# A change to a kernel

A Trainium2 kernel in Tile. Each change is traced through the code before it is run; then its result is given, and at the end why.

## The inputs

From the reference program:

~~~python
D_MODEL = 1024
BATCH = 1
SEQ = 256
DEPTH = 2
GRID_W = 64
CTX_LEN = 256
MIX_WIDTH = D_MODEL
GLA_WIDTH = MIX_WIDTH // 2
GLA_HEADS = 4
GLA_DV = GLA_WIDTH // GLA_HEADS
GLA_DK = GLA_DV // 2
GLA_KDIM = GLA_HEADS * GLA_DK
GLA_GATE_RANK = 16
GLA_GATE_NORM = 16.0
GLA_CHUNK = 64
NA_WIDTH = MIX_WIDTH - GLA_WIDTH
NA_HEADS = 8
NA_DH = NA_WIDTH // NA_HEADS
NA_WIN_H = 8
NA_WIN_W = 16
ROPE_BASE = 10000.0
D_FF = 11 * D_MODEL // 4
N_EXPERTS = 8
TOP_K = 2
D_FF_EXPERT = 7 * D_MODEL // 2
N_DENSE = (DEPTH + 1) // 2
N_MOE = DEPTH // 2
EPS = 1e-6
PROJ_SIZES = (GLA_KDIM, GLA_KDIM, GLA_WIDTH, GLA_WIDTH, 2 * GLA_GATE_RANK, NA_WIDTH, NA_WIDTH, NA_WIDTH)
PROJ_TOTAL = 2 * GLA_KDIM + 2 * GLA_WIDTH + 2 * GLA_GATE_RANK + 3 * NA_WIDTH
kernel_name = "hybrid_gla_natten_moe_dit"
_drawn_inputs = setup_inputs
def setup_inputs(seed: int = 0) -> dict:
    key = jax.random.key(seed)
    ks = jax.random.split(key, 24)
    nrm = lambda k, shape, scale: jax.random.normal(k, shape, jnp.float32) * scale
    D = D_MODEL
    return {
        "x": nrm(ks[0], (BATCH, SEQ, D), 1.0),
        "c": nrm(ks[1], (BATCH, D), 1.0),
        "ctx": nrm(ks[2], (BATCH, CTX_LEN, D), 1.0),
        "c_ctx": nrm(ks[3], (D,), 1.0),
        "w_ada": nrm(ks[4], (DEPTH, D, 6 * D), 0.5 * D ** -0.5),
        "b_ada": nrm(ks[5], (DEPTH, 6 * D), 0.02),
        "g_pre_mix": 1.0 + nrm(ks[6], (DEPTH, D), 0.02),
        "g_post_mix": 1.0 + nrm(ks[7], (DEPTH, D), 0.02),
        "g_pre_ffn": 1.0 + nrm(ks[8], (DEPTH, D), 0.02),
        "g_post_ffn": 1.0 + nrm(ks[9], (DEPTH, D), 0.02),
        "w_in": nrm(ks[10], (DEPTH, D, PROJ_TOTAL), D ** -0.5),
        "gla_w_gate": nrm(ks[11], (DEPTH, 2, GLA_GATE_RANK, GLA_KDIM), GLA_GATE_RANK ** -0.5),
        "gla_b_gate": nrm(ks[12], (DEPTH, 2, GLA_KDIM), 0.1),
        "gla_g_norm": 1.0 + nrm(ks[13], (DEPTH, GLA_DV), 0.02),
        "na_rpb": nrm(ks[14], (DEPTH, NA_HEADS, 2 * NA_WIN_H - 1, 2 * NA_WIN_W - 1), 0.1),
        "w_out": nrm(ks[15], (DEPTH, MIX_WIDTH, D), MIX_WIDTH ** -0.5),
        "ffn_w_gate": nrm(ks[16], (N_DENSE, D, D_FF), D ** -0.5),
        "ffn_w_up": nrm(ks[17], (N_DENSE, D, D_FF), D ** -0.5),
        "ffn_w_down": nrm(ks[18], (N_DENSE, D_FF, D), D_FF ** -0.5),
        "moe_w_router": nrm(ks[19], (N_MOE, D, N_EXPERTS), D ** -0.5),
        "moe_w_gate": nrm(ks[20], (N_MOE, N_EXPERTS, D, D_FF_EXPERT), D ** -0.5),
        "moe_w_up": nrm(ks[21], (N_MOE, N_EXPERTS, D, D_FF_EXPERT), D ** -0.5),
        "moe_w_down": nrm(ks[22], (N_MOE, N_EXPERTS, D_FF_EXPERT, D), D_FF_EXPERT ** -0.5),
    }
def setup_inputs(seed=0):
    import zlib
    import numpy as np
    out = dict(_drawn_inputs(seed))
    spreads = {}
    factors = {'g_post_mix': 2.848, 'na_rpb': 8.0, 'g_pre_ffn': 2.944, 'g_post_ffn': 8.0}
    for name, (base, spread) in spreads.items():
        noise = np.random.default_rng([zlib.crc32(name.encode()), seed]).standard_normal(out[name].shape)
        drawn = base * np.exp(spread * noise) if base else spread * noise
        out[name] = __import__('jax').numpy.asarray(drawn.astype(out[name].dtype))
    for name, factor in factors.items():
        out[name] = (out[name] * factor).astype(out[name].dtype)
    return out
~~~

## The kernel

This version passes the check below. Parts that the changes do not touch are left out, as marked.

~~~python
from contextlib import ExitStack
import numpy as np
import concourse.bass as bass
import concourse.tile as tile
from concourse import mybir
from concourse._compat import with_exitstack
F32 = mybir.dt.float32
F32R = mybir.dt.float32r
I32 = mybir.dt.int32
AF = mybir.ActivationFunctionType
ALU = mybir.AluOpType
AX = mybir.AxisListType
P = 128
D = 1024
KD = D // P
NT = 512
# ... lines 17 to 19 left out
NE = 8
# ... lines 21 to 26 left out
def make_consts():
    i = np.arange(P)
    s, c = i[:, None], i[None, :]
    same = (s // 64) == (c // 64)
    groups = {}
    def put(group, name, a):
        g = groups.setdefault(group, ([], {}))
        at = sum(x.shape[1] for x in g[0])
        a = np.asarray(a, np.float32)
        g[1][name] = (at, a.shape[1])
        g[0].append(a)
    put("base", "ident", np.eye(P))
# ... lines 39 to 41 left out
    put("base", "sel", sel)
    put("base", "one", np.ones((P, 1)))
    put("base", "eps", np.full((P, 1), EPS))
# ... lines 45 to 47 left out
            rot[d + 16, d] = -1.0
        else:
            rot[d - 16, d] = 1.0
    put("mix", "rot", rot)
    t = np.arange(256)
    row, col = (t // 64).astype(np.float32), (t % 64).astype(np.float32)
    inv = np.float32(10000.0) ** (-np.arange(16, dtype=np.float32) / np.float32(16))
    cos, sin = np.zeros((P, 256)), np.zeros((P, 256))
    for d in range(P):
        ang = (row if d % 64 < 32 else col) * inv[d % 16]
        cos[d], sin[d] = np.cos(ang), np.sin(ang)
    put("mix", "cos", cos)
    put("mix", "sin", sin)
    for nm, le, ref in (("F", s <= c, 32), ("B", s >= c, 31)):
        r = (c // 64) * 64 + ref
# ... lines 63 to 68 stand in the diff
    put("moe", "want", np.repeat(np.array([RANKS]), P, 0))
    return {k: (np.ascontiguousarray(np.concatenate(g[0], 1)), g[1]) for k, g in groups.items()}
CONSTS = make_consts()
AHEAD = 3
RANK_UNIT, GATHER_UNIT, ROOM_UNIT, IDS_UNIT = 3, 24, 72, 76
WHOLE_GATHER = 12
RING = 6
@with_exitstack
def kernel_body(ctx: ExitStack, tc: tile.TileContext, A: dict, out: bass.AP):
    nc = tc.nc
    NRAW, NSPL = 5, 3
    def sbuf(**kw):
        return tc.tile_pool(reuse_waits="tile", **kw)
    pers = ctx.enter_context(sbuf(name="pers", bufs=1))
    wp = ctx.enter_context(sbuf(name="wp", bufs=1))
# ... lines 84 to 93 left out
    def banks_of(wide, halves=False):
        class Scope:
            def __enter__(self):
# ... lines 97 to 99 left out
                n = self.held.enter_context(sbuf(name="ps", bufs=8 - 2 * wide, space=space)) if wide < 4 else None
                bank_pool.append((w, n))
            def __exit__(self, *a):
                bank_pool.pop()
                return self.held.__exit__(*a)
        return Scope()
    def ps():
        w, n = bank_pool[-1]
        if n is None:
            return w.tile([P, 1024], F32, tag="psw", name="psw")[:, 0:512]
        return n.tile([P, 512], F32, tag="ps", name="ps")
# ... lines 111 to 114 left out
    def load_consts(pool, group, later=False):
        arr, where = CONSTS[group]
        t = pool.tile([P, arr.shape[1]], F32, name="cst_" + group)
# ... lines 118 to 121 left out
        def get(name, lo=0, n=None):
            o, w = where[name]
            return t[:, o + lo:o + (w if n is None else lo + n)]
        return (get, load) if later else get
# ... lines 126 to 135 left out
    class Stream:
# ... lines 137 to 140 left out
        def load(self, n):
            for k in range(len(self.raw), min(n, len(self.jobs))):
                src, a = self.jobs[k][0]
                self.raw[k] = wraw(src() if callable(src) else src, a, *self.ring[0])
                self.ring.append(self.ring.pop(0))
# ... lines 146 to 154 left out
        def gen(self):
            for k, (_, fn) in enumerate(self.jobs):
                self.prime(k + 1 + self.ahead)
                yield from fn(*self.ready[k])
        def run(self):
            for _ in self.gen():
# ... lines 161 to 167 left out
    def weave(main, filler, each):
        due = 0.0
        for i, _ in enumerate(main):
# ... lines 171 to 174 left out
        for _ in filler:
# ... lines 176 to 181 left out
    def few(gen, n):
        for _ in range(n):
# ... lines 184 to 187 left out
    def rstd_of(pool, ss, n, inv):
# ... lines 189 to 191 left out
        nc.scalar.activation(y, ss, AF.Ln, scale=inv, bias=eps_col)
        nc.scalar.activation(y, y, AF.Exp, scale=-0.5)
        nc.vector.tensor_scalar(out=v, in0=ss, scalar1=-0.5 * inv, scalar2=-0.5 * EPS, op0=ALU.mult, op1=ALU.add)
# ... lines 195 to 199 left out
        nc.vector.scalar_tensor_tensor(out=y, in0=t, scalar=1.5, in1=y, op0=ALU.add, op1=ALU.mult)
# ... lines 201 to 219 left out
    nc.vector.tensor_copy(selbc, B_("sel").unsqueeze(2).to_broadcast([P, 2, P]))
    class Halves:
        def __init__(self, name):
            self.tags = [f"{name}{i}" for i in range(2)]
            self.tiles = [pers.tile([P, KD // 2, NT], F32R, tag=t, name=t) for t in self.tags]
        def __getitem__(self, at):
# ... lines 226 to 229 left out
            return self.tiles[i][p, lo if isinstance(k, int) else slice(lo, hi), t]
        def slots(self, r):
            return self.tiles[0].rearrange("p k t -> p (k t)")[:, r * D:(r + 1) * D].rearrange("p (k s) -> p k s", k=KD)
# ... lines 233 to 245 left out
    nc.vector.tensor_scalar(out=silu, in0=silu, scalar1=1.0, scalar2=None, op0=ALU.add)
# ... lines 247 to 252 left out
    def clear_rel(pool):
        far = pool.tile([P, 6 * 64], F32, name="far")
        nc.gpsimd.memset(far, -1e30)
        for l in range(2):
            nc.gpsimd.dma_start(relD[l].rearrange("h r q x c -> (r q) h (x c)"), far.unsqueeze(1).to_broadcast([P, 8, 6 * 64]))
# ... lines 258 to 268 left out
    def ada_rows(l, j, split=False):
        acc = ps()
        w = A["w_ada"][l]
        for half in range(2):
            raws = [wraw(kview(w, 2 * half + i, slice(j * 512, (j + 1) * 512)), 2) for i in range(2)]
            yield
            for g in range(4):
                nc.tensor.matmul(acc[32 * g:32 * g + 32, :], condS[:, 4 * half + g, :],
                                 raws[g // 2][:, g % 2 * 512:(g % 2 + 1) * 512], start=half == 0, stop=half == 1)
# ... lines 278 to 286 left out
    def ada_cols(l, js):
        def finish(j, rows):
            pc = ps()
# ... lines 290 to 292 left out
            nc.vector.tensor_reduce(out=o, in_=pc.rearrange("p (a g b) -> p a b g", a=4, g=4)[:, :, 0:2, :], axis=AX.X, op=ALU.add)
            nc.vector.tensor_tensor(out=o, in0=o, in1=bcol[:, l, 4 * j:4 * j + 4].unsqueeze(2).to_broadcast([P, 4, 2]), op=ALU.add)
        late = None
        for j in js:
            rows = yield from ada_rows(l, j)
            if late is not None:
# ... lines 299 to 303 left out
    def ada_wide(pool, groups):
        for l, js, conds, done in groups:
            combos = [(j, c) for j in js for c in conds]
            tiles = [pool.tile([P, D], F32, tag="t4", name="sums") for _ in range((len(combos) + 1) // 2)]
            acc = {jc: tiles[i // 2][:, i % 2 * 512:(i % 2 + 1) * 512] for i, jc in enumerate(combos)}
            for j in js:
                for u in range(4):
                    raw = wraw(kview(A["w_ada"][l], u, slice(j * 512, (j + 1) * 512)), 2)
                    yield
                    for kk in (2 * u, 2 * u + 1):
                        for c in conds:
# ... lines 315 to 317 left out
                            else:
                                nc.vector.scalar_tensor_tensor(out=o, in0=i_, scalar=s_, in1=o, op0=ALU.mult, op1=ALU.add)
            yield
            bank = ps()
            for i, jc in enumerate(combos):
                nc.tensor.matmul(bank[32 * i:32 * i + 32, :], ones, acc[jc], start=True, stop=True)
            yield from done(l, js, conds, bank)
    def wide_cols(l, js, conds, bank):
        rows = ad.pool.tile([P, 512], F32, tag="adarows", bufs=2, name="adarows")
        nc.scalar.activation(rows, bank, AF.Copy)
        yield
        pc = ps()
# ... lines 330 to 333 left out
        i_ = pc.rearrange("p (a j x) -> p j a x", a=4, j=n)[:, :, :, 0:33:32] if len(conds) == 2 else \
            pc.rearrange("p (a j x) -> p j a x", a=4, j=n)[:, :, :, 0:1].to_broadcast([P, n, 4, 2])
        b_ = bcol[:, l, 4 * js[0]:4 * js[0] + 4 * n].rearrange("p (j a) -> p j a", j=n)
        for q in range(n):
            nc.vector.tensor_tensor(out=o[:, q], in0=i_[:, q], in1=b_[:, q].unsqueeze(2).to_broadcast([P, 4, 2]), op=ALU.add)
        yield
    gate_rows = dp.tile([2, 512], F32, name="gate_rows")
    def wide_gate(l, js, conds, bank):
        bb, gb = (ad.pool.tile([P, 512], F32, tag=t, bufs=n, name=t) for t, n in (("bb", 2), ("gb", 1)))
        for i, j in enumerate(js):
            r = slice(32 * i, 32 * i + 32)
            nc.gpsimd.dma_start(bb[r], A["b_ada"][l:l + 1, j * 512:(j + 1) * 512].to_broadcast([32, 512]))
            nc.gpsimd.dma_start(gb[r], A["g_post"][2 + l:3 + l, i * 512:(i + 1) * 512].to_broadcast([32, 512]))
        yield
        rows = ad.pool.tile([P, 512], F32, tag="adarows", bufs=2, name="adarows")
        for t, i_ in ((bb, bank), (gb, rows)):
            nc.vector.tensor_tensor(out=rows[0:64], in0=i_[0:64], in1=t[0:64], op=ALU.add if t is bb else ALU.mult)
# ... lines 351 to 353 left out
    def load_gate(gt):
        gt[0] = gtb()
        nc.gpsimd.dma_start(gt[0], gate_rows.rearrange("a b -> (a b)").unsqueeze(0).to_broadcast([P, D]))
        yield
    scales = {}
    def ada_scale(l, which, k=slice(0, KD)):
# ... lines 360 to 364 left out
        nc.vector.scalar_tensor_tensor(out=sc[:, k, :], in0=modc[l][:, base + k.start:base + k.stop, :], scalar=1.0,
                                       in1=gpre[:, 2 * which + l, k].unsqueeze(2).to_broadcast([P, n, 2]),
                                       op0=ALU.add, op1=ALU.mult)
# ... lines 368 to 370 left out
    def ada_gate(l, which, conds, gt):
        for cnd in conds:
            gt[cnd] = gtb()
        for jj in range(2):
# ... lines 375 to 378 left out
            pin(nc.gpsimd.dma_start(bb, A["b_ada"][l:l + 1, j * 512:(j + 1) * 512].to_broadcast([P, 512])))
            gb = ad.pool.tile([P, 512], F32, tag="gb", bufs=1, name="gb")
            pin(nc.gpsimd.dma_start(gb, A["g_post"][2 * which + l:2 * which + l + 1, cols].to_broadcast([P, 512])))
            rows = yield from ada_rows(l, j, True)
            yield
            for cnd in conds:
                pb = ps()
# ... lines 386 to 388 left out
                nc.vector.tensor_tensor(out=o, in0=pb, in1=bb, op=ALU.add)
                nc.gpsimd.tensor_tensor(out=o, in0=o, in1=gb, op=ALU.mult)
            yield
    def norm_x(pool, x, sink=None, junk=None):
        ss = pool.tile([P, 1], F32, tag="n_ss", bufs=2, name="n_ss")
        xn = sink if sink is not None else pool.tile([P, D], F32, tag="t4", name="xn")
        if junk is None:
            junk = pool.tile([P, D], F32, tag="t4", name="junk") if sink is x else xn
        nc.scalar.activation(junk, x, AF.Square, accum_out=ss)
        y = rstd_of(pool, ss, 1, 1.0 / D)
# ... lines 399 to 401 left out
    def norm_T(h, tt, xn, sc, sh):
        cnd = tt // 2
        tok = slice(tt * P, (tt + 1) * P)
        for d4 in range(2):
            pt = ps()
# ... lines 407 to 409 left out
            for e in range(4):
# ... lines 411 to 413 left out
                if e % 2 == 0:
                    nc.vector.tensor_scalar(out=dst, in0=src, scalar1=sc[:, d, cnd:cnd + 1],
                                            scalar2=sh[:, d, cnd:cnd + 1], op0=ALU.mult, op1=ALU.add)
                else:
                    nc.scalar.activation(dst, src, AF.Identity, scale=sc[:, d, cnd:cnd + 1], bias=sh[:, d, cnd:cnd + 1])
            o = (slice(None), slice(4 * d4, 4 * d4 + 4), tok)
# ... lines 420 to 423 left out
    def proj_T(w, c0, nb, toks, after):
        a = 8 // nb
        banks = []
        def part(u, wr, wl, lo, hi):
            if not banks:
                banks.extend(ps() for _ in range(nb))
            for b in range(nb):
# ... lines 431 to 433 left out
                for i in range(a):
                    kk = a * u + i
                    s = slice(i * nb * P + b * P, i * nb * P + (b + 1) * P)
                    mm3(banks[b][:, t], wr[:, s], wl[:, s], HR[:, kk, t], HL[:, kk, t], kk == 0, kk == KD - 1)
                yield
        srcs = [(kview(w, u, slice(c0, c0 + nb * P), a * P), a) for u in range(nb)]
        return srcs, part, lambda: after(banks)
# ... lines 441 to 466 left out
    def proj_tok_jobs(w, c0, tts, lhs, nk, after, tail=0):
        banks = {}
        nu = nk // 2
        held = {}
        def mms(u, wr, wl, tt):
            for k2 in range(2):
# ... lines 473 to 475 left out
                mm3(banks[tt], lr, ll, wr[:, s], wl[:, s], kk == 0, kk == nk - 1)
        def job(u):
            def fn(wr, wl):
                if not banks:
                    banks.update({tt: ps() for tt in tts})
# ... lines 481 to 486 left out
                if u == nu - 1:
                    for tt in tts:
# ... lines 489 to 491 left out
                        after(tt, banks[tt])
# ... lines 493 to 495 left out
    def wide_jobs(w, tts, lhs, nk, after, tail, begin=None, apart=False):
        banks, held = {}, {}
        def mms(kk, wr, wl, tt, parts):
            lr, ll = parts
            t = slice(tt * P, (tt + 1) * P)
            for a_, b_ in ((lr, wr), (lr, wl), (ll, wr)):
                for half in range(2):
                    c = slice(half * 512, (half + 1) * 512)
                    o = banks[tt][half] if apart else banks[tt][:, c]
                    nc.tensor.matmul(o, a_[:, t], b_[:, c], start=kk == 0 and b_ is wr and a_ is lr,
                                     stop=kk == nk - 1 and a_ is ll)
        def job(kk):
            def fn(wr, wl):
                if not banks:
                    banks.update({tt: (ps_half(), ps_half()) if apart else ps2() for tt in tts})
# ... lines 511 to 517 left out
                if kk == nk - 1:
# ... lines 519 to 521 left out
                    for tt in tts:
                        for v in sorted(held):
                            mms(v, held[v][0], held[v][1], tt, held[v][2])
                            if side is not None:
                                next(side, None)
                            yield
                        side = after(tt, banks[tt])
                        yield
            return fn
        return [((w[kk * P:(kk + 1) * P, :].unsqueeze(1), 1), job(kk)) for kk in range(nk)]
    def h_lhs(kk, t):
        return HR[:, kk, t], HL[:, kk, t]
    def post(pool, gt, nxt, early=None):
        def after(tt, bank):
            u = pool.tile([P, D], F32, tag="t4", name="u")
            ss = pool.tile([P, 1], F32, tag="p_ss", bufs=2, name="p_ss")
            keep = keep_order if early and tt == 1 else (lambda ins: ins)
            keep(nc.scalar.activation(u, bank, AF.Square, accum_out=ss))
            keep(nc.vector.tensor_tensor(out=u, in0=bank, in1=gt[tt // 2], op=ALU.mult))
            if early and tt == 0:
                early()
            y = rstd_of(pool, ss, 1, 1.0 / D)
            nc.vector.scalar_tensor_tensor(out=xs[tt], in0=u, scalar=y, in1=xs[tt], op0=ALU.mult, op1=ALU.add)
            return nxt(pool, tt)
        return after
    def gla_parts(l, full, qtts, nq_tok, C, W, mx, gl, nv, o_sb):
        w = A["w_in"][l]
# ... lines 549 to 570 stand in the diff
            wg4 = ge.tile([P, 512], F32, name="wg4")
            nc.sync.dma_start(wg4, A["w_gate4"][l])
            bg = ge.tile([P, 512], F32, name="bg")
            nc.sync.dma_start(bg, A["b_gate"][l:l + 1, :].to_broadcast([P, 512]))
            gn = mx.tile([P, 1], F32, name="gn")
            nc.sync.dma_start(gn, A["g_norm"][l].rearrange("(p a) -> p a", a=1))
            nc.vector.tensor_scalar(out=gn, in0=gn, scalar1=0.5, scalar2=None, op0=ALU.mult)
            st.update(wlr=wlr, wg4=wg4, bg=bg, gn=gn)
        def low_rank(ge):
            plr = ps()
            for kk in range(KD):
                g = kk % 4
                for i, h in enumerate((HR, HL)):
                    nc.tensor.matmul(plr[32 * g:32 * g + 32, :], st["wlr"][:, kk, :], h[:, kk, :].bitcast(F32),
                                     start=kk < 4 and i == 0, stop=kk >= 4 and i == 1)
# ... lines 586 to 588 left out
        def gates(ge):
            gts = []
            yield
            for tt in range(4):
                pz = ps()
                nc.tensor.matmul(pz, st["lrT"][:, tt * P:(tt + 1) * P], st["wg4"], start=True, stop=True)
                z = xs[tt][:, 512:1024] if full else gl.tile([P, 512], F32, name=f"g{tt}")
                e = ge.tile([P, 512], F32, tag="e", bufs=2, name="e")
                nc.vector.tensor_tensor(out=z, in0=pz, in1=st["bg"], op=ALU.add)
# ... lines 598 to 604 left out
        def qk_after(banks):
            st["qT"] = gl.tile([P, 2, nq_tok], F32, name="qT")
            st["kT"] = gl.tile([P, 2, NT], F32, name="kT")
            for b in range(4):
                dst, hpi = (st["qT"], b) if b < 2 else (st["kT"], b - 2)
                n = nq_tok if b < 2 else NT
                if b % 2 == 0:
                    nc.scalar.activation(dst[:, hpi, :n], banks[b][:, :n], AF.Copy, scale=0.125 if b < 2 else 1.0)
                else:
                    nc.vector.tensor_scalar(out=dst[:, hpi, :n], in0=banks[b][:, :n], scalar1=0.125 if b < 2 else 1.0,
                                            scalar2=None, op0=ALU.mult)
        def rope(ge):
            yield
            for nm in ("kT", "qT"):
                dst = st[nm]
                pr = ps()
                for hpi in range(2):
                    nc.tensor.matmul(pr[:, hpi * 256:(hpi + 1) * 256], C("rot"), dst[:, hpi, 0:256], start=True, stop=True)
                rs = ge.tile([P, 2, 256], F32, tag="rope", bufs=1, name="rope")
                nc.vector.tensor_tensor(out=rs, in0=pr.rearrange("p (a t) -> p a t", a=2),
                                        in1=C("sin").unsqueeze(1).to_broadcast([P, 2, 256]), op=ALU.mult)
                lat = dst[:, :, 0:256]
                nc.vector.tensor_tensor(out=lat, in0=lat, in1=C("cos").unsqueeze(1).to_broadcast([P, 2, 256]), op=ALU.mult)
                nc.vector.tensor_tensor(out=lat, in0=lat, in1=rs, op=ALU.add)
                yield
        def v_after(tt, bank):
            nc.scalar.activation(v[tt], bank, AF.Copy)
        def nv_after(tt, bank):
            nc.scalar.activation(nv[tt], bank, AF.Copy)
        def core(gc):
            gts, qT, kT = st["g"], st["qT"], st["kT"]
            order = ([2, 3, 0, 1], [3, 2, 1, 0])
            items = [dict(step=s_, d=d, tt=order[d][s_], out=order[d][s_] in qtts) for s_ in range(4) for d in range(2)]
            obank, seen = {}, {}
            state = [None, None]
            def s0(it):
                g = gts[it["tt"]][:, it["d"] * 256:(it["d"] + 1) * 256]
                hi, lo = it["g"] = [gc.tile([P, 256], F32R, tag=nm, bufs=2, name=nm) for nm in ("ghi", "glo")]
# ... lines 643 to 645 left out
            def s1(it):
                d, tt = it["d"], it["tt"]
                nm = "FB"[d]
                tok = slice(tt * P, (tt + 1) * P)
                g = it["g"]
                pe = ps()
                for i in range(2):
                    nc.tensor.matmul(pe[:, 0:256], W("R" + nm), g[i], start=i == 0, stop=i == 1)
                for hpi in range(2):
                    nc.tensor.transpose(pe[:, 256 + hpi * P:256 + (hpi + 1) * P], kT[:, hpi, tok], ident)
                pb = ps()
                cols, n_, typed = W("T" + nm), 256, lambda ap: ap
                if not it["out"]:
                    first = P + (63 if d == 0 else 0)
                    cols, n_, typed = cols[:, first:first + 65:64].bitcast(F32), 2, lambda ap: ap.bitcast(F32)
                for hpi in range(2):
                    for i in range(2):
                        nc.tensor.matmul(pb[:, hpi * n_:(hpi + 1) * n_], typed(g[i][:, hpi * P:(hpi + 1) * P]), cols,
# ... lines 664 to 673 stand in the diff
                    it["dec"] = lambda hpi, c: E[:, hpi, c:c + 1]
                    return
                E = gc.tile([P, 2, 256], F32, tag="E", bufs=2, name="E")
                pbv = pb.rearrange("p (a t) -> p a t", a=2)
                nc.scalar.activation(E, pbv, AF.Exp)
                En = gc.tile([P, 2, P], F32, tag="ke", bufs=2, name="ke")
                nc.scalar.activation(En, pbv[:, :, 0:P], AF.Exp, scale=-1.0)
                Es = gc.tile([P, 2, 2], F32, tag="Es", bufs=3, name="Es")
# ... lines 682 to 724 stand in the diff
                for i in range(2):
                    cs = [(it, i if it["d"] == 0 else 1 - i) for it in pair]
                    for hpi in range(2):
# ... lines 728 to 763 stand in the diff
                if i + 1 < n:
                    s0(items[i + 1])
                if 0 <= i - 2 < n and i % 2:
                    s3(items[i - 3:i - 1])
                    yield
                if i < n:
                    s1(items[i])
                    yield
                if 0 <= i - 1 < n:
                    s2(items[i - 1])
                    yield
        def r_after(pool):
            def after(tt, bank):
                r = pool.tile([P, 512], F32, tag="r", bufs=2, name="r")
                nc.scalar.activation(r, bank, AF.Tanh, scale=0.5)
                nc.vector.scalar_tensor_tensor(out=r, in0=r, scalar=1.0, in1=bank, op0=ALU.add, op1=ALU.mult)
                nc.vector.tensor_tensor(out=o_sb[tt], in0=o_sb[tt], in1=r, op=ALU.mult)
# ... lines 781 to 783 left out
    def natt(l, full, C, first, nq, nk, nv, done):
        parts, lows = {}, {}
        def prep(b):
            pool = na if b % 2 else first[0].pool
            K2 = [pool.tile([P, NT], F32R, tag=f"K2{j}", bufs=1, name=f"K2{j}") for j in range(2)]
            Q2 = [pool.tile([P, nq.shape[2]], F32R, tag=f"Q2{j}", bufs=1, name=f"Q2{j}") for j in range(2)]
            if pool not in lows:
                lows[pool] = [pool.tile([P, nq.shape[2]], F32R, name=f"ql{j}") for j in range(2)]
# ... lines 792 to 809 left out
        def n1(it):
# ... lines 811 to 814 left out
            pS = ps()
            K2, Q2, ql = parts[b]
            tok = slice(cx * 256 + qt * P, cx * 256 + (qt + 1) * P)
            nc.tensor.matmul(pS[:, :n], Q2[j][:, tok], K2[j][:, NT - n:NT], start=True, stop=False)
            nc.tensor.matmul(pS[:, :n], ql[j][:, tok], K2[j][:, NT - n:NT], start=False, stop=True)
            if cx == int(full) and j == 1 and qt == 1 and b < 2:
                prep(b + 2)
            if not cx:
                nc.vector.tensor_tensor(out=pS[:, 0:256], in0=pS[:, 0:256],
                                        in1=Bt[b][:, j, 2 - 2 * qt:6 - 2 * qt, :].rearrange("p x c -> p (x c)"), op=ALU.add)
            nm = na.tile([P, 1], F32, tag="nm", bufs=5, name="nm")
            nc.vector.tensor_reduce(out=nm, in_=pS[:, :n], axis=AX.X, op=ALU.max, negate=True)
            pr = na.tile([P, 512], F32, tag="p", bufs=4, name="p")
            rs = na.tile([P, 1], F32, tag="rs", bufs=5, name="rs")
            nc.scalar.activation(pr[:, :n], pS[:, :n], AF.Exp, bias=nm, accum_out=rs)
# ... lines 830 to 835 left out
        def n2(it):
# ... lines 837 to 841 left out
            pt = ps()
# ... lines 843 to 846 left out
        def n3(it):
# ... lines 848 to 851 left out
            pts = [PTs.pop((b, cx, jj)) for jj in range(2)]
            bank = ps()
            for i, kb in enumerate(kbs):
                for jj in range(2):
                    h = 2 * b + jj
                    nc.tensor.matmul(bank[64 * jj:64 * jj + 64, 0:256], nv[kb][:, h * 64:(h + 1) * 64], pts[jj][:, i, :],
                                     start=i == 0, stop=i == len(kbs) - 1)
            done(b, cx, bank)
# ... lines 860 to 879 left out
    def mixer(l, fill_core, fill_na, out_w, qk=None, wx=None):
# ... lines 881 to 884 left out
        if full:
            o_sb = {tt: xs[tt][:, 0:512] for tt in range(4)}
        else:
            o_sb = {tt: xs[2][:, tt * 512:(tt + 1) * 512] for tt in range(2)}
        with banks_of(0), sbuf(name="mx", bufs=1) as mx:
            C, load_mix = load_consts(mx, "mix", later=True)
            arr, where = CONSTS["gla"]
            sums = mx.tile([P, arr.shape[1]], F32R, name="sums")
            def W(name, lo=0, n=None):
                o, w_ = where[name]
                return sums[:, o + lo:o + (w_ if n is None else lo + n)]
            def load_C():
                load_mix()
                raw = wp.tile([P, 1024], F32, tag="raw", bufs=NRAW, name="raw")
                nc.sync.dma_start(raw[:, :arr.shape[1]], A["c_gla"])
                nc.vector.tensor_copy(sums, raw[:, :arr.shape[1]])
# ... lines 901 to 906 left out
            def na_done(b, cx, bank):
                t = slice(cx * 256, cx * 256 + 256)
                nc.scalar.activation(HR[:, 4 + b, t], bank[:, 0:256], AF.Copy)
                nc.vector.tensor_tensor(out=HL[:, 4 + b, t], in0=bank[:, 0:256], in1=HR[:, 4 + b, t].bitcast(F32),
# ... lines 911 to 913 left out
            with sbuf(name="gl", bufs=1) as gl:
                G = gla_parts(l, full, qtts, nq_tok, C, W, mx, gl, nv, o_sb)
# ... lines 916 to 934 left out
                def nk_after(b0):
                    def after(banks):
                        for i in range(2):
                            nc.scalar.activation(nk[:, b0 + i, :], banks[i], AF.Copy)
                    return after
                def nq_after(b0):
                    def after(banks):
                        for i in range(2):
                            nc.scalar.activation(nq[:, b0 + i, :], banks[i][:, :nq_tok], AF.Copy, scale=0.125)
# ... lines 944 to 951 left out
                with sbuf(name="gc", bufs=1) as gc:
                    weave(G["core"](gc), chain(Stream(jobs).gen(), fill_core), 1)
                    na_prep(0)
                    sr.prime(3)
            def o_turn(tt):
                pt = ps()
                for b in range(4):
                    nc.tensor.transpose(pt[:, b * P:(b + 1) * P], o_sb[tt][:, b * P:(b + 1) * P], ident)
# ... lines 960 to 977 left out
    class Out:
# ... lines 979 to 989 left out
        def run(self, after, begin=log_tables):
# ... lines 991 to 994 left out
        def places(self):
            return [self.pool.tile([P, D], F32, tag="wl", bufs=KD - NSPL, name="hs") for _ in range(2)]
    NF = FF // P
    class Dense:
        def __init__(self, *first):
# ... lines 1000 to 1002 left out
            def keep(f0):
                def after(banks):
                    res[f0] = list(banks)
                return after
            def both(f0):
                def after(banks):
                    for b in range(2):
                        hid = self.hid[f0 + b]
                        nc.scalar.activation(hid, res[f0][b], AF.Silu)
                        nc.vector.tensor_tensor(out=hid, in0=hid, in1=banks[b], op=ALU.mult)
                return after
            specs = [[(wg, f0 * P, 2, [NT] * 2, keep(f0)), (wu, f0 * P, 2, [NT] * 2, both(f0))] for f0 in range(0, NF, 2)]
            self.head = Stream(halves_jobs(specs[0], *first))
# ... lines 1016 to 1042 left out
    NFB = FFE // 512
    class Router:
        def __init__(self, mo, mg, M, sc, sh):
            self.mo, self.mg, self.M = mo, mg, M
# ... lines 1047 to 1050 left out
            nc.vector.tensor_tensor(out=self.wsc[:, :, 0:NE], in0=wro, in1=sc[:, :, 0:1].to_broadcast([P, KD, NE]), op=ALU.mult)
            nc.vector.tensor_tensor(out=wro, in0=wro, in1=sh[:, :, 0:1].to_broadcast([P, KD, NE]), op=ALU.mult)
            wsh = mo.tile([P, NE], F32, name="wsh")
            nc.vector.tensor_reduce(out=wsh, in_=wro.rearrange("p k e -> p e k"), axis=AX.X, op=ALU.add)
            self.wsh = wsh
            self.ones = mo.tile([P, P], F32R, name="onesr")
            nc.vector.tensor_scalar(out=self.ones, in0=M("iota"), scalar1=0.0, scalar2=1.0, op0=ALU.mult, op1=ALU.add)
# ... lines 1058 to 1071 left out
        def norm_sq(self, tt, junk):
            self.ss = self.mo.tile([P, 1], F32, tag="n_ss", bufs=2, name="n_ss")
# ... lines 1074 to 1081 left out
        def rows_lo(self, tt, c=slice(0, D)):
# ... lines 1083 to 1166 left out
        def rank(self, pool):
# ... lines 1168 to 1173 left out
            at = mo.tile([P, n * n], F32, name="at")[:, 0:n * n].rearrange("p (a b) -> p a b", a=n)
# ... lines 1175 to 1182 left out
            self.T = mo.tile([P, 7, NE], F32, name="T")
# ... lines 1184 to 1206 left out
    class Experts:
# ... lines 1208 to 1221 left out
        def one_hot(self, es, tts=(0, 1)):
            R, mg = self.R, self.R.mg
            for tt in tts:
                G = mg.tile([P, 3, P], F32R, tag=f"G{tt}", name=f"G{tt}")
                for i, e in enumerate(es):
                    pos, sel, _ = self.of(e, tt)
# ... lines 1228 to 1260 left out
        def first(self, tt, ds, part):
# ... lines 1262 to 1337 left out
        def expert(self, e):
# ... lines 1339 to 1408 left out
            def dn(fb, j):
                first, last = fb == 0 and j == 0, fb == NFB - 1 and j == 3
# ... lines 1411 to 1443 left out
        def seen(self, src, a):
# ... lines 1445 to 1447 left out
        def scatter(self, e, ys):
# ... lines 1449 to 1455 left out
            def late():
                GT, acc = self.GT[e], self.sums
                for tt in range(2):
                    wsel = self.of(e, tt)[2]
                    for half in range(2):
                        c = slice(half * 512, (half + 1) * 512)
                        r, n = (slice(half * HALF, (half + 1) * HALF), 0) if small else (slice(0, P), half)
                        pa = ps()
# ... lines 1464 to 1474 left out
    def moe(gt_mix, gt_out, out_w):
# ... lines 1476 to 1479 left out
        with sbuf(name="mo", bufs=1) as mo:
            M = load_consts(mo, "moe")
            with sbuf(name="mg", bufs=1) as mg:
                R = Router(mo, mg, M, sc, sh)
                E = Experts(R, False, sc, sh, acc)
# ... lines 1485 to 1488 left out
                first = len(st.ring)
# ... lines 1490 to 1514 left out
                def post1(tt, bank):
                    u = xs[2]
                    ss = mo.tile([P, 2], F32, tag="p_ss", bufs=2, name="p_ss")
# ... lines 1518 to 1571 left out
            with banks_of(0), sbuf(name="fin", bufs=1) as fin:
                rm.close()
                u = [fin.tile([P, D], F32, name=f"f_u{tt}") for tt in range(2)]
                ss = [fin.tile([P, 1], F32, name=f"f_ss{tt}") for tt in range(2)]
# ... lines 1576 to 1583 left out
                with tc.If(most > 512):
                    with sbuf(name="mg2", bufs=1) as mg, sbuf(name="mw2", bufs=1) as mw:
# ... lines 1586 to 1590 left out
                        E = Experts(R, True, sc, sh, acc)
                        E.mw = E.ml = mw
                        E.rest_pos = [mw.tile([P, NE], F32, name=f"rest{tt}") for tt in range(2)]
# ... lines 1594 to 1627 left out
    def start(sp, xT, srcs, part, end):
        raws, acc, ss = {}, {}, []
# ... lines 1630 to 1825 left out
~~~

## The check

Each version is built for the chip and then run in the instruction-level simulator with its race detector on. The run must end, and the outputs must be finite and agree with the reference within bounds. A version can fail by a data race, a semaphore race, a deadlock, NaN or inf, wrong values, a read of memory that it has not written, or a refusal by the build. The simulator fills memory that was never written with NaN and refuses most reads of bytes that still belong to an earlier tile. Tile gives a tile its slot at its first write; tiles of one tag take their slots in the order in which the code first writes them, while other ready work may be reordered; a deadlock over slots is found when the kernel is built.

## Change 1, to the kernel above

~~~diff
--- before.py
+++ after.py
@@ -63,6 +63,7 @@
         le_ref = (s <= r) if nm == "F" else (s >= r)
         put("gla", "T" + nm, np.concatenate([(same & le) * 1.0 - (same & le_ref) * 1.0, (same & le) * 1.0], 1) / 16.0)
         put("gla", "R" + nm, (same & ~le) / 16.0)
+        put("gla", "M" + nm, le[:64, :64][i % 64] / 16.0)
     put("moe", "tri", s < c)
     put("moe", "iota", np.repeat(i[None, :], P, 0))
     put("moe", "fold", (s % 32) == np.arange(NE)[None, :])
@@ -549,22 +550,10 @@
         st = {}
         v4 = gl.tile([P, 4, 512], F32, name="v4")
         v = [v4[:, tt, :] for tt in range(4)]
-        zero = {}
-        def zt(nm, shape, n):
-            tiles = [gl.tile(shape, F32, name=f"{nm}_{i}") for i in range(n)]
-            for t in tiles:
-                nc.gpsimd.memset(t, 0.0)
-            zero[nm] = [tiles, 0]
-        def zget(nm):
-            z = zero[nm]
-            z[1] += 1
-            return z[0][(z[1] - 1) % len(z[0])]
-        zt("klz", [P, 2, 256], 2)
-        zt("qez", [P, 2, 2, P], 2)
-        zt("aT0", [P, 4, P], 1)
-        zt("aT1", [P, 4, P], 1)
-        zt("S0", [P, 2, 2, P], 2)
-        zt("S1", [P, 2, 2, P], 2)
+        keep = {}
+        for d in range(2):
+            keep[d] = gl.tile([P, 2, 2, 64], F32, name=f"aT{d}")
+            nc.gpsimd.memset(keep[d], 0.0)
         def gates_load(ge):
             wlr = ge.tile([P, KD, 32], F32, name="wlr")
             nc.sync.dma_start(wlr, A["w_lr"][l])
@@ -664,10 +653,8 @@
                                          start=i == 0, stop=i == 1)
                 et = gc.tile([P, 256], F32, tag="et", bufs=2, name="et")
                 nc.scalar.activation(et, pe[:, 0:256], AF.Exp)
-                it["klz"] = klz = zget("klz")
-                for c in range(2):
-                    r = slice(64 * c, 64 * c + 64)
-                    nc.vector.tensor_tensor(out=klz[r, c, :], in0=pe[r, 256:512], in1=et[r, :], op=ALU.mult)
+                it["kl"] = et
+                nc.vector.tensor_tensor(out=et, in0=pe[:, 256:512], in1=et, op=ALU.mult)
                 if not it["out"]:
                     E = gc.tile([P, 2, 2], F32, tag="Es", bufs=3, name="Es")
                     nc.scalar.activation(E, pb[:, 0:4].rearrange("p (a t) -> p a t", a=2), AF.Exp)
@@ -682,43 +669,48 @@
                 at = P + (63 if d == 0 else 0)
                 nc.vector.tensor_copy(Es, E[:, :, at:at + 65:64])
                 it["dec"] = lambda hpi, c: Es[:, hpi, c:c + 1]
-                it["qez"] = qez = zget("qez")
-                for c in range(2):
-                    r = slice(64 * c, 64 * c + 64)
-                    nc.vector.tensor_tensor(out=qez[r, :, c, :], in0=qT[r, :, tok], in1=E[r, :, 0:P], op=ALU.mult)
+                it["qe"] = qe = gc.tile([P, 2, P], F32, tag="qe", bufs=2, name="qe")
+                nc.vector.tensor_tensor(out=qe, in0=qT[:, :, tok], in1=E[:, :, 0:P], op=ALU.mult)
                 it["ke"] = En
                 nc.vector.tensor_tensor(out=En, in0=kT[:, :, tok], in1=En, op=ALU.mult)
                 it["qb"] = qb = gc.tile([P, 2, P], F32, tag="qb", bufs=3, name="qb")
                 nc.gpsimd.tensor_tensor(out=qb, in0=qT[:, :, tok], in1=E[:, :, P:2 * P], op=ALU.mult)
+            half = [slice(0, 64), slice(64, P)]
             def s2(it):
                 d, tt = it["d"], it["tt"]
+                banks = [ps() for _ in range(2)]
+                it["pdv"] = pdv = [b_[:, 0:256].rearrange("p (a t) -> p a t", a=2) for b_ in banks]
                 if it["out"]:
-                    pa = ps()
+                    pa = [b_[:, 256:384].rearrange("p (a t) -> p a t", a=2) for b_ in banks]
                     for hpi in range(2):
-                        nc.tensor.matmul(pa[:, hpi * 256:(hpi + 1) * 256], it["ke"][:, hpi, :],
-                                         it["qez"][:, hpi].rearrange("p a t -> p (a t)"), start=True, stop=True)
-                    it["aT"] = aT = zget(f"aT{d}")
-                    nc.vector.copy_predicated(aT, W("T" + "FB"[d], P, P).bitcast(I32).unsqueeze(1).to_broadcast([P, 4, P]),
-                                              pa.rearrange("p (a t) -> p a t", a=4))
-                pd = ps()
-                it["pdv"] = pdv = pd.rearrange("p (a c t) -> p a c t", a=2, c=2)
-                for c in range(2):
-                    for h in range(4):
-                        nc.tensor.matmul(pdv[64 * (h % 2):64 * (h % 2) + 64, h // 2, c, :],
-                                         it["klz"][:, c, h * 64:(h + 1) * 64], v[tt][:, h * P:(h + 1) * P],
-                                         start=True, stop=True)
+                        for c in range(2):
+                            for a in range(2):
+                                nc.tensor.matmul(pa[a][half[c], hpi, :], it["ke"][half[a], hpi, half[c]],
+                                                 it["qe"][half[a], hpi, half[c]], start=True, stop=True)
+                    it["aT"] = aT = keep[d]
+                    for a in range(2):
+                        nc.vector.copy_predicated(aT[:, :, a, :], W("M" + "FB"[d]).bitcast(I32).unsqueeze(1).to_broadcast([P, 2, 64]),
+                                                  pa[a])
+                for h in range(4):
+                    for c in range(2):
+                        nc.tensor.matmul(pdv[c][half[h % 2], h // 2, :], it["kl"][half[c], h * 64:(h + 1) * 64],
+                                         v[tt][half[c], h * P:(h + 1) * P], start=True, stop=True)
+            def o_bank(tt, a):
+                return obank[tt // 2][a][:, tt % 2 * 256:(tt % 2 + 1) * 256].rearrange("p (h t) -> p h t", h=2)
             def values(it):
                 d, tt = it["d"], it["tt"]
                 if it["out"]:
-                    first = tt not in obank
+                    first = tt // 2 not in obank
                     if first:
-                        obank[tt] = ps()
-                        seen[tt] = 0
-                    seen[tt] += 1
-                    ob = obank[tt]
-                    for h in range(4):
-                        nc.tensor.matmul(ob[:, h * P:(h + 1) * P], it["aT"][:, h, :], v[tt][:, h * P:(h + 1) * P],
-                                         start=first and h == 0, stop=False, skip_group_check=True)
+                        obank[tt // 2] = [ps() for _ in range(2)]
+                    seen[tt] = seen.get(tt, 0) + 1
+                    for a in (1, 0):
+                        for hpi in range(2):
+                            h = 2 * hpi + a
+                            for c in range(2):
+                                nc.tensor.matmul(o_bank(tt, a)[half[c], hpi, :], it["aT"][half[c], hpi, a, :],
+                                                 v[tt][half[c], h * P:(h + 1) * P], start=first and hpi == 0, stop=False,
+                                                 skip_group_check=True)
             def s3(pair):
                 for it in pair:
                     values(it)
@@ -728,36 +720,36 @@
                         for it, c in cs:
                             S = state[it["d"]]
                             if it["out"] and S is not None:
-                                nc.tensor.matmul(obank[it["tt"]][64 * c:64 * c + 64, hpi * 256:(hpi + 1) * 256],
-                                                 it["qb"][:, hpi, 64 * c:64 * c + 64], S[:, hpi].rearrange("p a t -> p (a t)"),
-                                                 start=False, stop=False, skip_group_check=True)
+                                for a in range(2):
+                                    nc.tensor.matmul(o_bank(it["tt"], a)[half[c], hpi, :], it["qb"][half[a], hpi, half[c]],
+                                                     S[half[a], hpi, :], start=False, stop=False, skip_group_check=True)
                     for it, c in cs:
                         if it["step"] < 3 or i == 0:
                             advance(it, c)
                 for it in pair:
-                    if it["out"] and seen[it["tt"]] == 2 and it["tt"] in obank:
-                        normalise(it["tt"], obank.pop(it["tt"]))
+                    if it["out"] and seen[it["tt"]] == 2:
+                        seen[it["tt"]] = 3
+                        normalise(it["tt"])
             def advance(it, c):
                 d = it["d"]
-                S, Sn = state[d], zget(f"S{d}")
-                for hpi in range(2):
-                    for h in range(2):
-                        r = slice(64 * h, 64 * h + 64)
-                        if S is None:
-                            nc.vector.tensor_copy(Sn[r, hpi, h, :], it["pdv"][r, hpi, c, :])
-                        else:
-                            nc.vector.scalar_tensor_tensor(
-                                out=Sn[r, hpi, h, :], in0=S[r, hpi, h, :], scalar=it["dec"](hpi, c)[r],
-                                in1=it["pdv"][r, hpi, c, :], op0=ALU.mult, op1=ALU.add)
+                S, Sn = state[d], gc.tile([P, 2, P], F32, tag=f"S{d}", bufs=2, name=f"S{d}")
+                if S is None:
+                    nc.vector.tensor_copy(Sn, it["pdv"][c])
+                else:
+                    for hpi in range(2):
+                        nc.vector.scalar_tensor_tensor(out=Sn[:, hpi, :], in0=S[:, hpi, :], scalar=it["dec"](hpi, c),
+                                                       in1=it["pdv"][c][:, hpi, :], op0=ALU.mult, op1=ALU.add)
                 state[d] = Sn
-            def normalise(tt, bank):
-                ob = bank.rearrange("p (h t) -> p h t", h=4)
-                o4 = o_sb[tt].rearrange("p (h t) -> p h t", h=4)
-                nc.scalar.activation(o4, ob, AF.Square)
+            def normalise(tt):
+                o4 = o_sb[tt].rearrange("p (h a t) -> p a h t", a=2, t=P)
+                for a in range(2):
+                    nc.scalar.activation(o4[:, a], o_bank(tt, a), AF.Square)
                 ss = gc.tile([P, 4], F32, tag="g_ss", bufs=1, name="g_ss")
-                nc.vector.tensor_reduce(out=ss, in_=o4, axis=AX.X, op=ALU.add)
+                nc.vector.tensor_reduce(out=ss, in_=o_sb[tt].rearrange("p (h t) -> p h t", h=4), axis=AX.X, op=ALU.add)
                 y = rstd_of(gc, ss, 4, 1.0 / P)
-                nc.vector.tensor_tensor(out=o4, in0=ob, in1=y.unsqueeze(2).to_broadcast([P, 4, P]), op=ALU.mult)
+                for a in range(2):
+                    nc.vector.tensor_tensor(out=o4[:, a], in0=o_bank(tt, a),
+                                            in1=y[:, a:4:2].unsqueeze(2).to_broadcast([P, 2, P]), op=ALU.mult)
             n = len(items)
             s0(items[0])
             for i in range(n + 2):
~~~

### Trace

1. The hunks, in order.
- Constants: adds "MF" and "MB" to group "gla", each [128, 64].
- Zero tiles: the `zt`/`zget` rings and their GpSimd memsets go; `keep[d]` [P,2,2,64] arrives, one memset each.
- `s1`, first part: `klz` is replaced by an in-place product in `et` (tag "et", bufs=2).
- `s1`, second part: `qez` is replaced by `qe` [P,2,P], tag "qe", bufs=2.
- `s2`: two `ps()` banks per item hold `pdv[c]` in columns 0:256 and `pa[a]` in 256:384; matmuls become 64-row tiles.
- `o_bank`, `values`: `obank[tt // 2]` is two banks, one per head parity `a`, shared by two token tiles.
- `s3`: state matmuls split by `a`; `obank` is no longer popped.
- `advance`: `Sn` is [P,2,P] from `gc`, tags "S0"/"S1", bufs=2.
- `normalise`: reads `o_bank(tt, a)` per parity.

2. Constants. Does the group still fit `raw` [P,1024]? Before: TF 256, RF 128, TB 256, RB 128, total 768. Adding 64 twice gives 896, below 1024. `le[:64, :64][i % 64]` gives row s%64, column c, nonzero where `le` holds, which equals the diagonal block of the old mask `W("T"..., P, P)`. It arrives through `tensor_copy(sums, raw...)` with the rest.

3. `et`. `activation(et, pe[:, 0:256], Exp)` writes all of it, then `tensor_tensor(out=et, in0=pe[:, 256:512], in1=et)` has one PSUM input and an exactly overlapping output. ScalarE and VectorE touch bank `pe`, but the second depends on `et`. `et` of item i now lives until `s2(i)` in trip i+1, after `s1(i+1)` takes the second slot. `s1(i+2)` needs the first slot, released by `s2(i)` earlier in program order. `qe` has the same lifetime with bufs=2, so both rings turn.

4. Values in `s2`. `pa[a][half[c], hpi, :]` contracts over `half[a]`, the 64 key dims of head 2·hpi+a, giving keys of chunk c by queries of chunk c. `aT[:, :, a, :]` takes it under the mask; the masked-off entries keep the memset zero, and the mask of `keep[d]` never changes. `pdv[c][half[h % 2], h // 2, :]` contracts the tokens `half[c]`. All of these are start=True, stop=True, so cleared bits lose nothing. Row tiles: `pa[a]` uses rows `half[a]` into bank a, `pdv[c]` uses rows `half[c]` into bank c. Each bank sees one row tile only.

5. PSUM slots, tag "ps", bufs = 8 under `banks_of(0)`. Items alternate d: tt = 2,3,3,2,0,1,1,0. At trip 3, `s3(items[0:2])` runs before `s1(3)`: `pdv` of items 0 and 1 hold 4 banks, `obank[1]` takes 2 when those items are "out", total 6. `advance` then frees the 4. Trip 7 has 4 + 2 for `obank[0]`; `obank[1]` had its last reader in `normalise` at trip 5. In the passing code the same point held 2 + 2. The woven filler also draws on `ps()`. The job list is in lines left out, so whether 8 is exceeded cannot be formed; a slot deadlock stays possible.

6. Written bits in `values`. First item on `obank[1]`: item 0, tt=2, columns 0:256. For a given a: hpi=0, c=0 has start=True and clears partitions 0-63 of the whole bank; c=1 clears 64-127. hpi=1 has start=False, finds clear bits and overwrites columns 128:256. Item 1, tt=3, has `first` False, writes columns 256:512 onto clear bits and overwrites. Items 2 and 3 add. The Trainium skill, page "PSUM — Partial Sum Buffer", names this idiom as sound: start on the first matmul per bank and quadrant, disjoint columns after. For `obank[0]`, item 4 (tt=0) is first in the same way. The sums come out right.

7. Row tiles in `values` and `s3`. In `values`, lhsT is `aT[half[c], hpi, a, :]`: row tile c, output partitions `half[c]` of bank a. In `s3`, lhsT is `qb[half[a], hpi, half[c]]`: row tile a, output partitions `half[c]` of bank a. Do two row tiles write one bank and quadrant?
- Bank 0, partitions 64-127: `values` writes from rows 64-127, `s3` from rows 0-63.
- Bank 1, partitions 0-63: `values` writes from rows 0-63, `s3` from rows 64-127.
- Inside `values`, c=0 and c=1 are different row tiles into one bank, on different quadrants.
The same skill page states that two TensorE writes from different row tiles of one tiling mode into one bank and quadrant collide, and that software must synchronise different row tiles on one bank. Under Tile two TensorE instructions get queue order only. Before the change every one of these matmuls contracted over all 128 rows, so no row tiles existed.

8. Does anything separate them? Trip 3, pair (item 0, item 1): both states are None, so i=0 issues no state matmul. `advance` writes `Sn` from `pdv` on VectorE; it does not read `obank`. At i=1 the state matmuls wait on `Sn` and `qb`, neither of which depends on the `values` matmuls of the pair. Trip 7, pair (item 4, item 5), both "out" in either layer, states set: TensorE order ends `values(5)` with a=0: (hpi 0, c 0), (0,1), (1,0), (1,1). The last is rows 64-127 into bank 0, partitions 64-127. Then i=0, hpi=0: item 4, c=0, a=0 is rows 0-63 into bank 0, partitions 0-63; a=1 is rows 64-127 into bank 1; item 5, c=1, a=0 is rows 0-63 into bank 0, partitions 64-127. Two matmuls lie between the conflicting pair and no semaphore on the earlier write. The Trainium skill, page "TensorE: Matmul & The Clock Gate", says matmuls start and end in program order, yet those in different row groups run concurrently, a few ns apart. The order `(1, 0)` adds no wait. The reverse case also occurs: the state matmuls of trip 7 into `obank[0]` precede `values(6)` at trip 9, with no reader of that bank between. This is an unordered pair of writes to one bank and quadrant.

9. `advance`. First call copies all of `pdv[c]` [P,2,128] into `Sn`; later calls write both hpi slices. `Sn` needs the slot of the state two back, whose readers precede it. The pointer scalar and `S` both start at partition 0. The removed memsets guarded blocks that no longer exist, so no unwritten byte is read.

10. `normalise`. `o4[:, a]` covers heads a and a+2; `ss` is in head order 2h+a, and `y[:, a:4:2]` picks the matching two. `normalise(3)` and `normalise(2)` share banks across ScalarE and VectorE; Tile serialises same-bank pairs of two engines within one tile. Setting `seen` to 3 prevents a repeat.

11. Weighing. Values, written bits, masks and SBUF rings close. The slot count of step 5 is only possible and rests on unseen lines. The fault in the printed lines is step 8: both row tiles write each output bank on the same quadrants with queue order alone, in every layer. The forecast is a PSUM bank conflict reported as a data race, with a slot deadlock second and a pass possible if the spacing of the matmuls suffices.

Verdict before the run: it fails with a data race (chance of passing: 36 in 100).

### Result

The version failed with a data race.

~~~text
PsumBankConflict: PSUM bank conflict (core 0): PE WRITE(ps_1126) and the earlier PE WRITE(ps_1126) both use PSUM bank 7, partitions 64-95, and nothing orders them: the earlier instruction is PE instruction #524 and engine PE is only synchronized with PE instructions through #488. PSUM collision: two Tensor Engine matmuls from different row tiles (stationary operands at SBUF partitions 64 and 0, tiling mode 64x64) write the same PSUM bank quadrant (partitions 64-127 and 64-127) without ordering. The PE array runs different row tiles of one tiling mode concurrently; on trn2 this is NRT error 1004 (PSUM_COLLISION) at 4 or more fp32 columns per matmul and silently wrong sums at 1-2 columns.
Prior Instruction I-1143 :  PE Matmult out=[dt.float32@ps_1126_set+33152:[[512, 64], [1, 128]]] in=[dt.float32@v4_114_set+132864:[[2048, 64], [1, 128]], dt.float32@aT1_117_set+16512:[[256, 64], [1, 64]]] start_tensor_calc=False stop_tensor_calc=False tile_size=(64, 64) tile_position=(64, 64) 
Current Instruction I-1148 :  PE Matmult out=[dt.float32@ps_1126_set+32768:[[512, 64], [1, 128]]] in=[dt.float32@S0_1144_set:[[256, 64], [1, 128]], dt.float32@qb_934_set+64:[[256, 64], [1, 64]]] start_tensor_calc=False stop_tensor_calc=False tile_size=(64, 64) tile_position=(0, 64) 
~~~

## Trying a fix

Steps 7 and 8 found it: I-1143 is `values` (`aT1`, rows 64, tile (64, 64)), I-1148 the state matmul (`S0`, rows 0, tile (0, 64)), both into `ps_1126`, partitions 64-127. One side must contract over all rows; widening only `aT` leaves the compact `S` intact.

~~~diff
--- before.py
+++ after.py
@@ -553,5 +553,5 @@
         keep = {}
         for d in range(2):
-            keep[d] = gl.tile([P, 2, 2, 64], F32, name=f"aT{d}")
+            keep[d] = gl.tile([P, 2, 2, P], F32, name=f"aT{d}")
             nc.gpsimd.memset(keep[d], 0.0)
         def gates_load(ge):
@@ -690,6 +690,8 @@
                     it["aT"] = aT = keep[d]
                     for a in range(2):
-                        nc.vector.copy_predicated(aT[:, :, a, :], W("M" + "FB"[d]).bitcast(I32).unsqueeze(1).to_broadcast([P, 2, 64]),
-                                                  pa[a])
+                        for r in half:
+                            nc.vector.copy_predicated(aT[r, :, a, r],
+                                                      W("M" + "FB"[d])[r].bitcast(I32).unsqueeze(1).to_broadcast([64, 2, 64]),
+                                                      pa[a][r])
                 for h in range(4):
                     for c in range(2):
@@ -708,8 +710,6 @@
                         for hpi in range(2):
                             h = 2 * hpi + a
-                            for c in range(2):
-                                nc.tensor.matmul(o_bank(tt, a)[half[c], hpi, :], it["aT"][half[c], hpi, a, :],
-                                                 v[tt][half[c], h * P:(h + 1) * P], start=first and hpi == 0, stop=False,
-                                                 skip_group_check=True)
+                            nc.tensor.matmul(o_bank(tt, a)[:, hpi, :], it["aT"][:, hpi, a, :], v[tt][:, h * P:(h + 1) * P],
+                                             start=first and hpi == 0, stop=False, skip_group_check=True)
             def s3(pair):
                 for it in pair:
~~~

`values` now uses all 128 rows, and the state matmuls reach bank `a` only from rows `half[a]`, so no two row tiles of one mode share a quadrant. Off-diagonal blocks of `aT` stay zero from the memset. The two `aT` tiles add 2 KiB per partition, less than the removed rings used. The risk is that full-array and 64x64 writes in one bank also need ordering, or that a hidden value fault appears. Chance of passing: 82 in 100.

The patched version passed the check.

The run confirms that the checker accepts full-array `values` matmuls beside 64x64 state matmuls in one bank, and that the values agree; the patched version was not run on a chip. The patch cures the fault. It gives up the row tiles in `values` and the halved `aT`, and it makes four mask copies per item that has outputs, where change 1 made two and the kernel before it one. "One side must contract over all rows" is too strong: separate banks or a real wait would also serve.

## Why change 1 failed

Two 64x64 row tiles may not write one bank and quadrant with queue order only. The Trainium skill, page "PSUM — Partial Sum Buffer", gives the rule: error 1004 at 4 or more columns.

In the original kernel both matmuls contracted over all 128 rows against zero-padded tiles, which kept row tiles out of the output banks.

A chip is exposed too: these writes are 128 columns wide.

The trace in hindsight. Steps 7 and 8 decided it. Step 8 noted that trip 3's i=1 state matmuls depend on no `values` matmul, but ran trip 7 in detail; the reported pair is the earlier one, trip 3. Step 8 is wrong to count its reverse case as unordered: `values(6)` reads `aT`, whose `copy_predicated` waits on the `pa` matmuls of `s2(6)`, and the code issues those after trip 7's state matmuls, so that pair is ordered as long as TensorE keeps the code's order.

Step 5 rested on left-out lines. The build went through, so its slot deadlock did not occur, and the patched version keeps the same `ps()` calls. Step 7's c=0/c=1 pair vanishes in the patched version. The spacing doubt in step 11 is settled for the checker: it demands ordering.

To carry over. When a change turns zero-padded 128-row matmuls into 64-row tiles, list for each PSUM bank and quadrant the start partition of every stationary operand that writes it, across all accumulating stages. Two different row tiles of one tiling mode there need separate banks or quadrants, a real dependency (a wait or an explicit drain), the same start partition, or one side kept at full height, checked from the first trip on.
